# Multi-layer mixer with stick-breaking, windowed and latent attention and gated projections

A Trainium2 kernel in Tile, and a series of changes to it. Each change is traced through the code, then its result is given.

The kernel streams weight chunks over the sync queue into `"ws"` tiles, splits each into a high and a low float32r part with ScalarE and VectorE, and multiplies by activations split the same way. In the first block `Group` forms two output tiles at once from seven products per pair of input tiles, with operands kept in `XS`, and `expand` interleaves the last products of one group with the next. Side work such as gates, pooling windows and the per-head `stick` attention runs as generators that are resumed against a modelled clock between groups of matmuls. Nearly all activations live in 544-column tiles of the tag `"u"`, and head outputs and gates are spilled to DRAM and reloaded. Tile's dependencies order the engines and return a tile's slot after all of its accessors.

## The inputs

The reference program's inputs, by name, type and shape:

~~~text
x: float32 [1, 512, 2048]
meta_tokens: float32 [16, 2048]
norm_gain: float32 [1, 2048]
w_in: float32 [1, 2048, 10240]
pool_w: float32 [1, 4, 256, 256]
pool_scale: float32 [1, 1024]
w_attn_up: float32 [1, 1024, 2048]
w_pool_up: float32 [1, 1024, 2048]
w_out: float32 [1, 2048, 2048]
final_gain: float32 [2048]
attn_norm_g_2: float32 [2, 2048]
w_in_2: float32 [2, 2048, 4032]
swa_sinks_2: float32 [2, 16]
q_a_norm_g_2: float32 [2, 384]
kv_a_norm_g_2: float32 [2, 256]
w_q_b_2: float32 [2, 384, 1536]
w_kv_b_2: float32 [2, 256, 2048]
w_out_2: float32 [2, 2048, 2048]
final_norm_g_2: float32 [2048]
~~~

## The kernel

This version passes the check below. Parts that the changes do not touch are left out, as marked.

~~~python
import numpy as np
import concourse.bass as bass
import concourse.tile as tile
from concourse import mybir
F32 = mybir.dt.float32
F32R = mybir.dt.float32r
AF = mybir.ActivationFunctionType
ALU = mybir.AluOpType
AX = mybir.AxisListType
PSUM = bass.MemoryType.PSUM
DRAM = bass.MemoryType.DRAM
P = 128
D = 2048
KT = D // P
S = 512
META = 16
NT = S + META
EPS = 1e-6
CH = 1024
STAGE_BUFS = 4
H_BUFS = 3
L_BUFS = 3
AHEAD = 2
U_BUFS = 81
HALF = META + S // 2
UW = 2 * HALF
EVEN_ODD = [*range(0, KT, 2), *range(1, KT, 2)]
SIDE_BANKS = 4
STEP = 4000
C_ID, C_MASK, C_TRI, C_END = 0, 128, 256, 384
L_COS, L_SIN, L_D, L_END = 0, 512, 1024, 1536
V_NG, V_FG, V_G0, V_G1, V_FG2, V_PS, V_QA, V_KV, V_SK, V_END = 0, 16, 32, 48, 64, 80, 88, 94, 98, 130
ZC0 = [0, 112, 240, 368, 496]
ZW = [512, 400, 272, 144, 16]
ZN = [128, 128, 128, 128, 16]
def mmcost(n):
    return max(108.0, 216.0 * n / 512)
class Unit:
    def __init__(self, chunks, body):
        self.chunks = chunks
        self.body = body
class Job:
    def __init__(self, load=None, src=None, frees=(), half=False):
        self.load, self.src, self.frees, self.half = load, src or self, frees, half
        self.after = self.later = ()
        self.tile = None
        self.w = load.shape[-1] if load is not None else src.w
class Flush:
    def __init__(self, unit):
        self.unit = unit
class Group:
    def __init__(self, blocks, X, evacs, cols, meta=0):
        self.b, self.X, self.evacs, self.cols, self.meta = blocks, X, evacs, cols, meta
class K:
    def __init__(self, nc, tc, ins, out):
        self.nc, self.tc, self.i, self.out = nc, tc, ins, out
        self.clock = 0.0
        self.gens = []
        self.side_live = 0
        self.hold = None
        self.held = []
    def U(self, name, dt=F32):
        return self.up.tile([P, UW], dt, tag="u", name=name)
    def UR(self, name):
        return self.U(name, F32R)
    def small(self, name):
        return self.smp.tile([P, 4], F32, tag="sm", name=name)
    def bank(self, name):
        return self.pp.tile([P, 512], F32, tag="b", name=name)
    def side_bank(self, name):
        self.side_live += 1
        return self.bank(name)
    def done(self, n=1):
        self.side_live -= n
    def start(self, gen, ready=0.0):
        g = [gen, self.clock + ready, 0, False]
        self.gens.append(g)
        return g
    def advance(self, g):
        try:
            cost, delay, need = next(g[0])
            self.clock += cost
            g[1] = self.clock + delay
# ... lines 84 to 93 left out
    def need(self, *gs):
        for g in gs:
            while not g[3]:
                if self.side_live + g[2] > SIDE_BANKS:
                    others = [x for x in self.gens if x is not g]
                    self.advance(others[0])
                else:
                    self.advance(g)
    def run(self, plan):
        plan = self.expand(plan)
        self.jobs = []
        for u in plan:
            if isinstance(u, Unit):
                for c in u.chunks:
                    if not isinstance(c, Job):
                        c = Job(load=c[0], half=True) if isinstance(c, tuple) else Job(load=c)
                        c.frees = (c,)
                    self.jobs.append(c)
# ... lines 112 to 114 left out
        for u in plan:
            if isinstance(u, Unit):
                for cost in u.body():
                    self.clock += cost
# ... lines 119 to 122 left out
    def fetch(self, n):
        while self.di < min(n, len(self.jobs)):
            j = self.jobs[self.di]
            if j.load is not None:
                if self.raw >= STAGE_BUFS:
                    break
                self.raw += 1
                t = j.tile = self.wp.tile([P, CH], F32, tag="ws", bufs=STAGE_BUFS, name="ws")
                cuts = [0, 256, j.w] if self.di == 0 else [0, j.w]
                for a, b in zip(cuts, cuts[1:]):
                    self.nc.sync.dma_start(t[:, a:b], j.load[:, a:b])
            self.di += 1
    def ahead(self, n):
        n = min(n, len(self.jobs))
        while self.si < n:
# ... lines 138 to 142 left out
            h = self.wp.tile([P, CH], F32R, tag="wh", bufs=H_BUFS, name="wh")
            if j.half:
                h3 = h.rearrange("p (k c) -> p k c", c=P)
                t3 = t[:, :w].rearrange("p (k c) -> p k c", c=64)
                self.nc.scalar.copy(h3[:, :, :64], t3)
                self.nc.vector.tensor_tensor(h3[:, :, 64:], t3, h3[:, :, :64].bitcast(F32), ALU.subtract)
                l = None
            else:
                l = self.wp.tile([P, CH], F32R, tag="wl", bufs=L_BUFS, name="wl")
                cuts = [0, 256, w] if self.si == 0 else [0, w]
                for a, b in zip(cuts, cuts[1:]):
                    self.nc.scalar.copy(h[:, a:b], t[:, a:b])
                    self.nc.vector.tensor_tensor(l[:, a:b], t[:, a:b], h[:, a:b].bitcast(F32), ALU.subtract)
                    if self.si == 0 and a == 0:
# ... lines 157 to 161 left out
            for x, y in late:
                self.nc.gpsimd.dma_start(x.tile[:, :w], y, accum_op=ALU.add)
            self.si += 1
    def chunk(self):
        self.ahead(self.ci + 1 + AHEAD)
        self.fetch(self.si + STAGE_BUFS)
        w = self.split_w.pop(self.ci)
        self.ci += 1
        return w
    def expand(self, plan):
        out, left, mid = [], [], []
        for n, u in enumerate(plan):
            if isinstance(u, Group):
                p1, p2, q5, p3, p6, p7, q4 = self.products(u)
                x3, x7, x4 = [[x] for x in left] or ([], [], [])
                out += [p1, *x3, *x7, *mid, p2, q5, *x4, p6]
                left, mid = [p3, p7, q4], []
            elif isinstance(u, Flush):
                p3, p7, q4 = left
                out += [p3, p7, u.unit, q4]
                left = []
            elif left and isinstance(u, Unit):
                mid.append(u)
            else:
                out.append(u)
        return out
    def products(self, g):
        nc = self.nc
        b11, b21, b12, b22 = g.b
        st = {}
        lo, mid, hi = g.cols
        lom = lo - g.meta
        p1, p2, p6, p3 = Job(load=b11), Job(load=b21), Job(load=b22), Job(load=b12)
        q5, p7, q4 = Job(src=p1), Job(src=p3, frees=(p3,)), Job(src=p1, frees=(p1,))
        p2.frees = (p2,)
        p3.frees = (p6,)
        p6.src, p3.src = p1, p6
        p1.later = ((p1, b12),)
        q5.after = ((p1, p6),)
        p6.later = ((p3, b22), (p1, b21))
        job = {"p1": p1, "p2": p2, "p3": p3, "q5": q5, "p6": p6, "p7": p7, "q4": q4}
        def product(key, op, region, first, after):
            c0, c1 = (mid, hi) if op in ("A22", "S1", "S3") else (lom if key in ("p1", "p2", "p3", "p6") else lo, mid)
            def body():
                wh, wl = self.chunk()
                if first:
                    st[region] = self.bank("g" + region)
                o = st[region][:, c0 - lom:c1 - lom] if c0 < mid else st[region][:, lo - lom:mid - lom]
                mm = nc.tensor.matmul
                nj = len(g.X)
                for part in range(2):
                    for n in range(nj):
                        xh, xl, oh, ol = g.X[n][op]
                        xh, xl = xh[:, oh + c0:oh + c1], xl[:, ol + c0:ol + c1]
                        sl = slice(n * P, n * P + P)
                        if part == 0:
                            mm(o, wh[:, sl], xh, start=first and n == 0, stop=False, skip_group_check=True)
                            mm(o, wh[:, sl], xl, start=False, stop=False, skip_group_check=True)
                        else:
                            mm(o, wl[:, sl], xh, start=False, stop=n == nj - 1, skip_group_check=True)
                        if n % 4 == 3 or part == 0 and n % 2:
                            yield 4 * 118
                after(st[region])
            return Unit([job[key]], body)
        wide = slice(0, mid - lom)
        one, two = slice(lom, mid), slice(mid, hi)
        main = slice(lo - lom, mid - lom)
        def after1(a):
            st["y0"], st["y1"] = self.U("y0"), self.U("y1")
            nc.scalar.copy(st["y0"][:, two], a[:, main])
            if g.meta:
                nc.scalar.copy(st["y0"][:, hi:hi + g.meta], a[:, :g.meta])
        def after2(a):
            nc.scalar.copy(st["y0"][:, one], a[:, wide])
        def after5(c):
            nc.vector.tensor_tensor(st["y1"][:, two], c[:, main], st["y0"][:, two], ALU.subtract)
        def after6(b):
            y = st["y1"]
            nc.vector.tensor_tensor(y[:, lo:mid], b[:, main], st["y0"][:, two], ALU.add)
            if g.meta:
                nc.vector.tensor_tensor(y[:, lom:lo], b[:, :g.meta], st["y0"][:, hi:hi + g.meta], ALU.add)
        def after3(c):
            v = st["y1"][:, one]
            nc.vector.tensor_tensor(v, c[:, wide], v, ALU.subtract)
# ... lines 246 to 249 left out
        def after4(b):
            nc.vector.tensor_tensor(st["y0"][:, two], b[:, main], st["y0"][:, two], ALU.add)
            g.evacs[0](st["y0"])
        return (product("p1", "A11", "a", True, after1), product("p2", "A12", "a", False, after2),
                product("q5", "S1", "c", True, after5), product("p3", "S4", "c", False, after3),
                product("p6", "S2", "b", True, after6), product("p7", "S3", "b", False, after7),
                product("q4", "A22", "b", False, after4))
    def mm3(self, out, a, b, start, stop, skip=False):
        (ah, al), (bh, bl) = a, b
        mm = self.nc.tensor.matmul
        mm(out, ah, bh, start=start, stop=False, skip_group_check=skip)
        mm(out, ah, bl, start=False, stop=False, skip_group_check=skip)
        mm(out, al, bh, start=False, stop=stop, skip_group_check=skip)
    def low(self, l, src, h, eng=None):
        (eng or self.nc.vector).tensor_tensor(l, src, h.bitcast(F32), ALU.subtract)
    def split(self, h, l, src, eng=None):
        self.nc.scalar.copy(h, src)
        self.low(l, src, h, eng)
# ... lines 268 to 298 left out
    def release(self):
# ... lines 300 to 303 left out
        self.held.clear()
    def unit(self, src, rhs, evac, ntok=S, lo=0, kts=None, pre=None):
        nk = src.shape[-1] // P
        kts = kts or list(range(nk))
        chunks = [src[:, c:min(c + CH, nk * P)] for c in range(0, nk * P, CH)]
        def body():
            if pre:
                pre()
            if ntok <= 512:
                b = self.bank("pm")
                outs = [(b[:, :ntok], lo, lo + ntok)]
            else:
                h = ntok // 2
                b = [self.bank("pm"), self.bank("pm2")]
                outs = [(b[0][:, :h], lo, lo + h), (b[1][:, :h], lo + h, lo + ntok)]
            for c in range(len(chunks)):
                w = self.chunk()
                yield from self.gemm(w, kts[c * 8:c * 8 + 8], rhs, outs, c == 0, c == len(chunks) - 1)
            self.evacuate(evac, b)
# ... lines 323 to 325 left out
        def body():
            bs = [self.bank("pm") for _ in srcs]
            for c in range(2):
                for n, b in enumerate(bs):
                    w = self.chunk()
                    yield from self.gemm(w, kts[c * 8:c * 8 + 8], rhs, [(b[:, :S], lo, lo + S)], c == 0, c == 1)
                    if c == 1:
                        self.evacuate(evacs[n], b)
# ... lines 334 to 367 left out
    def halves(self, acc, n):
        h, l = self.UR("ach"), self.UR("acl")
        self.split(h[:, :n], l[:, :n], acc[:, :n])
        return [h, l]
# ... lines 372 to 384 left out
    def build(self):
        nc, tc, i = self.nc, self.tc, self.i
        with tc.tile_pool(name="cst", bufs=1) as cp, tc.tile_pool(name="wp", bufs=1, reuse_waits="tile") as self.wp, \
                tc.tile_pool(name="up", bufs=U_BUFS, reuse_waits="tile") as self.up, \
                tc.tile_pool(name="smp", bufs=16, reuse_waits="tile") as self.smp, \
                tc.tile_pool(name="pp", bufs=8, space=PSUM, reuse_waits="tile") as self.pp, \
                tc.tile_pool(name="dp", bufs=1, space=DRAM) as self.dp, tc.manual_schedule():
            nc.scalar.preload_act_table_set("natural_log_exp_and_others")
            self.vec = cp.tile([P, V_END], F32, name="vec")
            self.cst = cp.tile([P, C_TRI], F32, name="cst")
            self.ident = self.cst[:, C_ID:C_ID + P]
            self.maskneg = self.cst[:, C_MASK:C_MASK + P]
            self.ones = cp.tile([P, P], F32, name="ones")
            nc.vector.memset(self.ones, 1.0)
            self.trir = cp.tile([P, 2 * P], F32R, name="trir")
            self.rsb = cp.tile([P, NT], F32, name="rsb")
            self.v4 = [cp.tile([16, 2, P], F32R, name=f"v4_{n}") for n in range(2)]
            self.xs = [self.dp.tile([KT, P, S], F32, name=f"xs{n}") for n in range(2)]
            self.smd = self.dp.tile([2 * KT, P, S], F32, name="smd")
            self.oad = [self.dp.tile([8, P, S], F32, name=f"oad{n}") for n in range(2)]
            self.opd = [self.dp.tile([8, P, S], F32, name=f"opd{n}") for n in range(2)]
# ... lines 406 to 410 left out
    def vcol(self, base, n):
        return self.vec[:, base + n:base + n + 1]
    def block1(self, plan):
# ... lines 414 to 460 left out
        def build(xts):
            for j in range(KT // 2):
# ... lines 463 to 474 left out
                self.split(h[:, :NT], l[:, :NT], a[:, :NT])
                s4 = self.UR("s4")
                self.split(s4[:, :HALF], s4[:, HALF:], b[:, :HALF])
                b3.append(b)
                X0, X1 = self.X[2 * j], self.X[2 * j + 1]
# ... lines 480 to 483 left out
        def build3():
            self.need(st["build"])
            for j, b in enumerate(b3):
                h, l = self.X[2 * j]
                c = slice(HALF, NT)
                self.split(h[:, c], l[:, c], b[:, c])
            self.X.clear()
        X = self.X
        XS = self.XS = []
        b3 = []
        hd = [dict() for _ in range(8)]
        self.oa, self.op = [None] * 8, [None] * 8
        def wt(n):
            return i["w_in"][n]
        def rs_mult(y, c=1.0, lo=META):
            nc.vector.scalar_tensor_tensor(y[:, lo:NT], y[:, lo:NT], c, self.rsb[:, lo:NT], ALU.mult, ALU.mult)
        def gate_gen(y, done):
            yield 0, 0, 0
            e, p = self.U("sg"), y[:, META:NT]
            nc.vector.tensor_scalar(e[:, :S], p, -80.0, None, ALU.max)
            yield 0, 1500, 0
# ... lines 505 to 509 left out
            yield 0, 1500, 0
            nc.gpsimd.tensor_tensor(e[:, :S], p, e[:, :S], ALU.mult)
            done(e)
        def ev_gate(d, key):
            def f(y):
                rs_mult(y)
                d["g", key] = self.start(gate_gen(y, lambda e: d.__setitem__(key, e)), 1500)
            return f
        def split_gen(y, lo, done, eng=None):
            yield 0, 0, 0
            h, l = self.UR("eh"), self.UR("el")
            nc.scalar.copy(h[:, :NT - lo], y[:, lo:NT])
            yield 0, 1000, 0
            self.low(l[:, :NT - lo], y[:, lo:NT], h[:, :NT - lo], eng)
            done((h, l))
        def ev_q(d):
            def f(y):
                rs_mult(y, P ** -0.5)
                d["gq"] = self.start(split_gen(y, META, lambda r: d.__setitem__("q", r)), 1500)
            return f
        def ev_k(d):
            def f(y):
                rs_mult(y, 1.0, 0)
                def done(r):
                    d["k"] = r
                    self.need(d["gq"])
                    d["gen"] = self.start(self.stick(d))
                self.start(split_gen(y, 0, done, nc.gpsimd), 1500)
            return f
        def ev_v(d):
            def f(y):
                rs_mult(y, 1.0, 0)
                d["v"] = y
            return f
        def group(n0, n1, evacs, meta=0):
            blocks = [i["w_in"][n][:, c:c + CH] for n in (n0, n1) for c in (0, CH)]
            return Group(blocks, XS, evacs, (META, HALF, NT), meta)
        def sig(n, p):
            self.start(sig_gen(n, p), 1500)
        def sig_gen(n, p):
            yield 0, 0, 0
            e = self.U("sg")
            nc.vector.tensor_scalar(e[:, :S], p, -80.0, None, ALU.max)
            yield 0, 1500, 0
            nc.scalar.activation(e[:, :S], e[:, :S], AF.Exp, scale=-1.0)
            yield 0, 500, 0
            nc.scalar.activation(e[:, :S], e[:, :S], AF.Ln, bias=1.0)
            yield 0, 500, 0
            nc.scalar.activation(e[:, :S], e[:, :S], AF.Exp, scale=-1.0)
            nc.scalar.dma_start(self.smd[n], e[:, :S])
        def ev_m(n):
            def f(b):
                p = self.U("p")
                nc.vector.tensor_tensor(p[:, :S], b, self.rsb[:, META:NT], ALU.mult)
                sig(n, p[:, :S])
            return f
        def sv_m(n):
            def f(y):
                rs_mult(y)
                sig(n, y[:, META:NT])
            return f
        us, gps, ug = {}, {}, {}
        def ev_u(t):
            def f(u):
                rs_mult(u, 1.0, 0)
                ug[t] = self.start(pool_gen(t, u), 1500)
            return f
        def pool_gen(t, u):
            yield 0, 0, 0
# ... lines 579 to 581 left out
            while k < w:
                nx = self.U("win")
                lo = META - w + 2 * k
                nc.gpsimd.tensor_tensor(nx[:, lo:NT], cur[:, lo:NT], cur[:, lo - k:NT - k], ALU.add)
                cur, k = nx, 2 * k
                yield 0, 1400, 0
            pl = self.U("pl")
            nc.vector.scalar_tensor_tensor(pl[:, :S], cur[:, META:NT], 1.0 / w, u[:, META:NT], ALU.mult, ALU.subtract)
            yield 0, 1000, 0
            h, l = self.UR("plh"), self.UR("pll")
            nc.scalar.copy(h[:, :S], pl[:, :S])
            yield 0, 1000, 0
            self.low(l[:, :S], pl[:, :S], h[:, :S])
            us[t] = (h, l)
        def spill_gen(t, src, dst):
            yield 0, 0, 0
            h, l = self.UR("sph"), self.UR("spl")
            nc.scalar.copy(h[:, :S], src[:, :S])
            nc.scalar.dma_start(dst[0][t], h[:, :S].bitcast(F32))
            yield 0, 1000, 0
            self.low(l[:, :S], src[:, :S], h[:, :S])
            yield 0, 1500, 0
            nc.scalar.dma_start(dst[1][t], l[:, :S].bitcast(F32))
        def mix(g):
            chunks = [i["w_pl"][g]]
            def body():
                w = self.chunk()
                self.need(ug.pop(2 * g), ug.pop(2 * g + 1), gps["g", 2 * g], gps["g", 2 * g + 1])
                rhs = [us.pop(2 * g), us.pop(2 * g + 1)]
                for e in range(2):
                    b = self.bank("pm")
                    yield from self.gemm(w, [0, 1], rhs, [(b, 0, S)], True, True, off=e * P, stride=2 * P)
                    t = 2 * g + e
                    o = self.U("opf")
                    nc.vector.scalar_tensor_tensor(o[:, :S], b, self.vcol(V_PS, t), gps.pop(t)[:, :S], ALU.mult, ALU.mult)
                    self.start(spill_gen(t, o, self.opd), 1500)
            return Unit(chunks, body)
        def reload(dst, src, ts):
            def f():
                for t in ts:
                    h, l = dst[t] = self.UR("rh"), self.UR("rl")
                    nc.sync.dma_start(h[:, :S].bitcast(F32), src[0][t])
                    nc.sync.dma_start(l[:, :S].bitcast(F32), src[1][t])
            return f
        self.spill_gen = spill_gen
        NP = 8
        plan.append(load)
        plan.append(self.pair_unit([wt(48), wt(49)], X, [ev_m(0), ev_m(1)], lo=META, kts=EVEN_ODD))
        for n in range(2, NP):
            plan.append(self.unit(wt(48 + n), X, ev_m(n), lo=META, kts=EVEN_ODD))
        plan.append(build3)
        def gate_group(n):
            return [group(48 + n, 49 + n, (sv_m(n), sv_m(n + 1)))]
        ms_ = iter(range(NP, 2 * KT, 2))
        rest = []
        for g in range(4):
            a, b = 2 * g, 2 * g + 1
            rest.append(gate_group(next(ms_)) + gate_group(next(ms_)))
            rest.append([group(32 + a, 33 + a, (ev_u(a), ev_u(b)), META),
                         group(40 + a, 41 + a, (ev_gate(gps, a), ev_gate(gps, b)))])
            if g == 3:
                rest[-1].append(reload(self.oa, self.oad, range(1)))
            rest[-1] += gate_group(next(ms_)) + ([mix(g)] if g < 3 else [])
        for h in range(8):
            d = hd[h]
            d["n"] = h
            plan.append(group(h, 24 + h, (ev_q(d), ev_gate(d, "gs"))))
            plan.append(group(8 + h, 16 + h, (ev_k(d), ev_v(d)), META))
            plan += rest[h]
        def attention_done():
            self.need(*list(self.gens))
            reload(self.oa, self.oad, range(1, 8))()
        plan.append(Flush(mix(3)))
        plan.append(XS.clear)
        plan.append(attention_done)
        merged = [None] * KT
        sm = {}
        def pre_s(base, n):
            def f():
                for j in ([0, 1] if n == 0 else [n + 1] if n + 1 < KT else []):
                    sm[base + j] = self.U("sm")
                    nc.sync.dma_start(sm[base + j][:, :S], self.smd[base + j])
            return f
        def ev_ya(n):
            def f(b):
                merged[n] = self.U("mg")
                nc.vector.tensor_tensor(merged[n][:, :S], b, sm.pop(n)[:, :S], ALU.mult)
            return f
        for n in range(KT):
            plan.append(self.unit(i["w_au"][n], self.oa, ev_ya(n), pre=pre_s(0, n)))
            if n in (3, 7):
                plan.append(reload(self.op, self.opd, range(n - 3, n + 1)))
        ms = []
        def ev_yp(n):
            def f(b):
                if n == 0:
                    self.oa.clear()
                t, mg = self.U("yp"), merged[n]
                nc.vector.tensor_tensor(t[:, :S], b, sm.pop(KT + n)[:, :S], ALU.mult)
                nc.vector.tensor_tensor(t[:, :S], t[:, :S], mg[:, :S], ALU.add)
                h, l = self.UR("mh"), self.UR("ml")
                self.split(h[:, :S], l[:, :S], t[:, :S])
                ms.append((h, l))
                merged[n] = None
            return f
        for n in range(KT):
            plan.append(self.unit(i["w_pu"][n], self.op, ev_yp(n), pre=pre_s(KT, n)))
        acc = {}
        def ev_out(n):
            def f(b):
                if n == 0:
                    self.op.clear()
                    acc[0], acc[1] = self.U("acc1"), self.U("acc2")
                xr, hs, fg = xres.pop(n), self.U("hs"), self.U("fgx")
                nc.vector.tensor_tensor(hs[:, :S], b, xr[:, :S], ALU.add)
                nc.scalar.activation(fg[:, :S], hs[:, :S], AF.Copy, scale=self.vcol(V_FG, n))
                nc.sync.dma_start(self.xs[0][n], fg[:, :S])
                h, l = self.UR("xh"), self.UR("xl")
                g = self.vcol(V_G0, n)
                nc.scalar.activation(h[:, :S], fg[:, :S], AF.Copy, scale=g)
                nc.vector.scalar_tensor_tensor(l[:, :S], fg[:, :S], g, h[:, :S].bitcast(F32), ALU.mult, ALU.subtract)
                for a, t in ((0, hs), (1, fg)):
                    sq = self.U("sq")
                    nc.scalar.activation(sq[:, :S], t[:, :S], AF.Square)
                    self.addto(acc[a], sq, S, n == 0)
                self.X.append((h, l))
            return f
        xres = {}
        def pre_x(n):
            def f():
                xres[n] = self.U("xr")
                nc.sync.dma_start(xres[n][:, :S], i["xT"][n][:, META:])
            return f
        for n in range(KT):
            plan.append(self.unit(i["w_out"][n], ms, ev_out(n), pre=pre_x(n)))
        def rms2():
            ms.clear()
            self.norm = self.hold = self.start(self.rms_both(acc))
        plan.append(rms2)
    def rms_both(self, acc):
# ... lines 722 to 726 left out
        for a, o, e in ((hs[0], ms, EPS), (hs[1], m2, None)):
            for ps, lo, hi in self.colsum(a, S, "pms", self.trir[:, P:]):
                if e:
                    nc.vector.tensor_scalar(o[:, :S], ps, -1.0 / D, e, ALU.mult, ALU.add)
                else:
                    nc.vector.tensor_scalar(o[:, :S], ps, -1.0 / D, None, ALU.mult)
                self.done()
        self.rs1 = self.U("rs1")[:, :S]
        yield from self.rsqrt(ms, self.rs1, S, 4 * mmcost(S))
        nc.vector.tensor_tensor(m2[:, :S], m2[:, :S], self.rs1, ALU.mult)
        nc.vector.tensor_tensor(m2[:, :S], m2[:, :S], self.rs1, ALU.mult)
        nc.vector.tensor_scalar(m2[:, :S], m2[:, :S], EPS, None, ALU.add)
        yield from self.rsqrt(m2, r2, S)
        nc.vector.tensor_tensor(self.rsb[:, :S], r2[:, :S], self.rs1, ALU.mult)
        acc.clear()
    def stick(self, d):
        nc = self.nc
        mm = nc.tensor.matmul
        q, k, v = d.pop("q"), d.pop("k"), d.pop("v")
        yield 0, 3000, 2
        self.need(d["g", "gs"])
        ps, p4 = self.side_bank("pv"), self.side_bank("pv4")
        for b in range(4):
            nc.tensor.transpose(ps[:, b * P:b * P + P], v[:, b * P:b * P + P], self.ident)
        nc.tensor.transpose(p4[:16, :P], v[:, 4 * P:NT], self.ident)
        vh, vl = self.UR("vh"), self.UR("vl")
        nc.scalar.copy(vh[:, :S], ps)
        self.low(vl[:, :S], ps, vh[:, :S])
        v4 = self.v4[d["n"] % 2]
        nc.scalar.copy(v4[:, 0], p4[:16, :P])
        self.low(v4[:, 1], p4[:16, :P], v4[:, 0])
        del v
        self.done(2)
        yield 5 * 109, 3000, 1
        z, sp, am, cum, spf, spa, af = {}, {}, {}, {}, {}, {}, {}
        rest = [self.UR("sph"), self.UR("spl")], [self.UR("ah"), self.UR("al")], [self.UR("ch"), self.UR("cl")]
        off = {2: 0, 3: 272, 4: 416}
        def place(which, b):
            if b >= 2:
                return [t[:ZN[b], off[b]:off[b] + ZW[b]] for t in rest[which]]
            return [t[:, :ZW[b]] for t in (self.UR("sh"), self.UR("sl"))]
        def mask(t, b):
            dw = min(112 if b == 0 else P, ZW[b])
            base = META if b == 0 else 0
            nc.gpsimd.affine_select(t[:ZN[b], :dw], t[:ZN[b], :dw], [[1, dw]], ALU.is_gt, 0.0, base=base, channel_multiplier=-1)
        def scores(b):
            nb, w, c0 = ZN[b], ZW[b], ZC0[b]
            z[b] = self.side_bank("z")
            o = z[b][:nb, :w]
            ks, qs = slice(b * P, b * P + nb), slice(c0, S)
            self.mm3(o, (k[0][:, ks], k[1][:, ks]), (q[0][:, qs], q[1][:, qs]), True, True, True)
            a = spa[b] = self.U("spa")[:nb, :w]
            nc.scalar.activation(a, o, AF.Abs)
            nc.scalar.activation(a, a, AF.Exp, scale=-1.0)
            nc.scalar.activation(a, a, AF.Ln, bias=1.0)
            return 3 * mmcost(w)
        def soft(b):
            nb, w = ZN[b], ZW[b]
            s = spf[b] = spa.pop(b)
            nc.vector.scalar_tensor_tensor(s, z[b][:nb, :w], 0.0, s, ALU.max, ALU.add)
            mask(s, b)
            return 0
        def halves(b):
            s = spf[b]
            sp[b] = place(0, b)
            self.split(sp[b][0], sp[b][1], s)
            if b == 4:
                cum[4] = sp[4]
            elif b:
                n2 = ZN[b + 1]
                nc.gpsimd.tensor_tensor(s[:n2, P:], s[:n2, P:], spf.pop(b + 1), ALU.add)
            return 0
        def later(b):
            cum[b] = place(2, b)
            self.split(cum[b][0], cum[b][1], spf[b])
            return 0
        def weights(b):
            nb, w = ZN[b], ZW[b]
            o = z.pop(b)
            c = 0
            parts = [(sp.pop(b), b, self.trir[:nb, :nb])]
            if b < 4:
                parts.insert(0, (cum.pop(b + 1), b + 1, self.trir[:ZN[b + 1], P:P + nb]))
# ... lines 810 to 817 left out
            nc.scalar.activation(a, o[:nb, :w], AF.Exp)
            self.done()
            mask(a, b)
            return c
        def probs(b):
            am[b] = place(1, b)
            self.split(am[b][0], am[b][1], af.pop(b))
            return 0
        W, Z = weights, scores
        for ops, need in (
            (((Z, 4), (Z, 3)), 1),
            (((soft, 4), (soft, 3), (Z, 2)), 1),
            (((halves, 4), (halves, 3), (soft, 2), (Z, 1)), 0),
            (((later, 3), (halves, 2), (soft, 1)), 0),
            (((later, 2), (halves, 1), (W, 4), (W, 3)), 1),
            (((later, 1), (Z, 0), (probs, 4), (probs, 3)), 0),
            (((W, 2), (soft, 0)), 0),
            (((W, 1), (halves, 0), (probs, 2)), 0),
            (((probs, 1),), 0),
            (((W, 0),), 0),
            (((probs, 0),), 1),
        ):
            c = 0
            for f, b in ops:
                c += f(b)
            yield c, STEP, need
        k = q = None
        yield 0, 1500, 1
        spf.clear()
        rest[0].clear()
        rest[2].clear()
        o = self.side_bank("o")
        c = 0
        for n, (x, y) in enumerate(((0, 0), (0, 1), (1, 0))):
            for b in range(5):
                vv = v4[:, x] if b == 4 else (vh, vl)[x][:, b * P:b * P + P]
                mm(o[:, ZC0[b]:S], vv, am[b][y], start=n == 0 and b == 0, stop=n == 2 and b == 4, skip_group_check=True)
                c += mmcost(ZW[b])
        t = self.U("of")
        nc.vector.tensor_tensor(t[:, :S], o, d.pop("gs")[:, :S], ALU.mult)
        self.done()
        yield c, 1500, 0
        yield from self.spill_gen(d["n"], t, self.oad)
    def layer(self, plan, l):
        nc, i = self.nc, self.i
        X = self.X
# ... lines 864 to 869 left out
        def scaled(b, name, c=1.0):
            rs_ready()
            t = self.U(name)
            nc.vector.scalar_tensor_tensor(t[:, :S], b, c, self.rsb[:, :S], ALU.mult, ALU.mult)
            return t
        def ev_ka(b):
            t = scaled(b, "kf")
            st["K"] = []
            for kv in range(2):
                hh, ll = self.UR("khh"), self.UR("kll")
                src = t[64 * kv:64 * kv + 64, :S]
                own, oth = slice(64 * kv, 64 * kv + 64), slice(64 - 64 * kv, 128 - 64 * kv)
                nc.scalar.copy(hh[own, :S], src)
                nc.scalar.copy(hh[oth, :S], src)
                self.low(ll[own, :S], src, hh[own, :S])
                self.low(ll[oth, :S], src, hh[own, :S])
                st["K"].append((hh, ll))
        def ev_va(b):
            st["gv"] = self.start(va_gen(scaled(b, "vf")))
        def va_gen(t):
            yield 0, 8000, 1
            ps = self.side_bank("pvt")
            for n in range(4):
                nc.tensor.transpose(ps[:, n * P:n * P + P], t[:, n * P:n * P + P], self.ident)
            p3 = ps.rearrange("p (a c) -> p a c", a=4)
            st["V"] = []
            for kv in range(2):
                h = self.UR("vh")
                h3 = h[:, :S].rearrange("p (a c) -> p a c", a=4)
                src = p3[:, :, 64 * kv:64 * kv + 64]
                nc.scalar.copy(h3[:, :, :64], src)
                self.low(h3[:, :, 64:], src, h3[:, :, :64])
                st["V"].append(h)
            self.done()
            yield 4 * 109, 0, 0
        def stack(t):
            sa, sb = self.UR("sa"), self.UR("sb")
            nc.scalar.copy(sa[:64, :S], t[:64, :S])
            nc.scalar.copy(sb[64:, :S], t[64:, :S])
            self.low(sa[64:, :S], t[:64, :S], sa[:64, :S])
            self.low(sb[:64, :S], t[64:, :S], sb[64:, :S])
            return sa, sb
        qs = {}
        self.ya = ya = []
        def ev_qa(n):
            def f(b):
                qs[n] = stack(scaled(b, "qf", 64 ** -0.5))
            return f
        def gate(b):
            p, gs = scaled(b, "p"), self.U("gs")
            e = self.sigmoid_of(p[:, :S])
            nc.gpsimd.tensor_tensor(gs[:, :S], p[:, :S], e[:, :S], ALU.mult)
            return gs
        def ev_ga(n):
            def f(b):
                self.need(st["gv"])
                self.swa_last = self.start(self.swa(l, n, qs.pop(n), gate(b), st["K"][n // 4], st["V"][n // 4], ya), 3000)
            return f
        def constants(**which):
            def f():
                for name, c in which.items():
                    t = self.U("lc")
                    nc.sync.dma_start(t[:, :S], i["lay"][:, c:c + S])
                    setattr(self, name, t)
# ... lines 934 to 943 left out
            def f(b):
                t = scaled(b, "cf")
                if n == 0:
                    accs[key] = self.U("cacc")
                sq = self.U("sq")
                nc.scalar.activation(sq[:, :S], t[:, :S], AF.Square)
                self.addto(accs[key], sq, S, n == 0)
                cf[key].append(t)
                if last:
                    st["g" + key] = self.start(norm_c(key))
# ... lines 954 to 983 left out
            def body():
                b = self.bank("pm")
                for c in range(2):
                    w = self.chunk()[0]
                    for n in range(8):
                        for p in range(2):
                            mm = nc.tensor.matmul
                            mm(b, w[:, n * P:n * P + P], X[8 * c + n][p][:, :S], start=c + n + p == 0, stop=c + n + p == 9)
                        yield 2 * mmcost(S)
                rs_ready()
                x, t = self.U("krf"), self.U("krt")
                nc.scalar.copy(t[:64, :S], b[64:])
                nc.vector.tensor_tensor(x[:64, :S], b[:64], t[:64, :S], ALU.add)
                nc.vector.tensor_tensor(x[:64, :S], x[:64, :S], self.rsb[:64, :S], ALU.mult)
                def use(r):
                    h, lo = self.UR("krh"), self.UR("krl")
                    nc.scalar.copy(h[:64, :S], r[:64, :S])
                    nc.scalar.copy(h[64:, :S], r[:64, :S])
                    self.low(lo[:64, :S], r[:64, :S], h[:64, :S])
                    self.low(lo[64:, :S], r[:64, :S], h[:64, :S])
                    st["KR"] = (h, lo)
                st["gr"] = self.start(rope(x, 64, use))
# ... lines 1006 to 1014 left out
            def f(b):
                gb[n] = gate(b)
# ... lines 1017 to 1023 left out
            def f(b):
                nc.scalar.copy(hh[:, :S], b)
                self.low(ll[:, :S], b, hh[:, :S])
# ... lines 1027 to 1041 left out
                def use(r):
                    d["qr"] = stack(r)
# ... lines 1044 to 1084 left out
            def f(b):
                xr = xres.pop(n)
                part[n] = self.U("part")
                nc.vector.tensor_tensor(part[n][:, :S], b, xr[:, :S], ALU.add)
# ... lines 1089 to 1091 left out
            def f():
                for j in ([0, 1] if n == 0 else [n + 1] if n + 1 < KT else []):
                    xr = xres[j] = self.U("xr")
                    nc.sync.dma_start(xr[:, :S], self.xs[l][j])
                    if l == 0:
                        nc.gpsimd.tensor_tensor(xr[:, :S], xr[:, :S], self.rs1, ALU.mult)
# ... lines 1098 to 1119 left out
            def f(b):
                if n == 0:
                    acc[0] = self.U("xacc")
                x = self.U("x1")
                nc.vector.tensor_tensor(x[:, :S], b, part.pop(n)[:, :S], ALU.add)
                sq = self.U("sq")
                nc.scalar.activation(sq[:, :S], x[:, :S], AF.Square)
                self.addto(acc[0], sq, S, n == 0)
                nc.sync.dma_start(self.xs[1][n], x[:, :S])
                h, lo = self.UR("xh"), self.UR("xl")
                g = self.vcol(V_G1, n)
                nc.scalar.activation(h[:, :S], x[:, :S], AF.Copy, scale=g)
                nc.vector.scalar_tensor_tensor(lo[:, :S], x[:, :S], g, h[:, :S].bitcast(F32), ALU.mult, ALU.subtract)
                X.append((h, lo))
# ... lines 1134 to 1137 left out
            def end():
                ybl.clear()
                self.norm = self.hold = self.start(self.rms_gen(acc.pop(0), S, D, self.rsb))
            plan.append(end)
            return
        H = S // 2
        NL = H_BUFS
        xg, kept, rests = {}, {}, []
        def ev_last(n, lo, hi):
            def f(b):
                if n == 0:
                    acc[0] = self.U("xacc")
                w = hi - lo
                x, sq = self.U("x2"), self.U("sq")
                nc.vector.tensor_tensor(x[:, :w], b[:, :w], part[n][:, lo:hi], ALU.add)
                def rest():
                    yield 0, 1200, 0
                    nc.scalar.activation(sq[:, :w], x[:, :w], AF.Square)
                    if n == 0:
                        nc.gpsimd.tensor_copy(acc[0][:, lo:hi], sq[:, :w])
                    elif n < KT - 1:
                        nc.gpsimd.tensor_tensor(acc[0][:, lo:hi], acc[0][:, lo:hi], sq[:, :w], ALU.add)
                    for t in range(lo // H, hi // H):
                        key = n // 2, t
                        if key not in xg:
                            xg[key] = self.U("xg")
                        c = t * H - lo
                        nc.scalar.activation(xg[key][:, n % 2 * H:n % 2 * H + H], x[:, c:c + H], AF.Copy, scale=self.vcol(V_FG2, n))
                rests.append(self.start(rest()))
                if n == KT - 1:
                    self.need(*rests)
                    g = self.start(finish(lo // H, [acc[0][:, lo:hi], sq]))
                    if hi == S:
                        self.need(g)
            return f
        def store(t, n, x):
            dst = self.out[2 * n:2 * n + 2].rearrange("a p c -> p a c")[:, :, t * H:t * H + H]
            (nc.sync, nc.scalar)[n % 2].dma_start(dst, x[:, :S].rearrange("p (a c) -> p a c", a=2))
# ... lines 1176 to 1192 left out
            def body():
                if not t:
                    kept[n] = self.chunk()
                b = self.bank("pm")
                yield from self.gemm(kept[n], range(8), ybl, [(b[:, :H], t * H, t * H + H)], True, True)
                ev_last(n, t * H, t * H + H)(b)
# ... lines 1199 to 1366 left out
def layouts(v):
    c = np.ascontiguousarray
    f = np.float32
    def coltiles(w, n):
        k = w.shape[0] // P
        return c(w[:, :n * P].reshape(k, P, n, P).transpose(2, 1, 0, 3).reshape(n, P, k * P))
    def cols(g):
        return g.reshape(-1, P).T
# ... lines 1375 to 1420 left out
    lay[:, L_COS:L_COS + S] = np.tile(cs, (4, 1))
# ... lines 1422 to 1424 left out
def kernel(**inputs):
# ... lines 1426 to 1429 left out
    ins = {n: nc.dram_tensor(n, t.shape, mybir.dt.from_np(t.dtype), kind="ExternalInput").ap() for n, t in arrays.items()}
    out = nc.dram_tensor("out", (KT, P, S), F32, kind="ExternalOutput").ap()
# ... lines 1432 to 1437 left out
~~~

## The check

Each version is built for the chip and then run in the instruction-level simulator with its race detector on. The run must end, and the outputs must be finite and agree with the reference within bounds. A version can fail by a data race (a PSUM bank conflict among them), a semaphore race, a deadlock, NaN or inf, wrong values, a read of memory that it has not written, or a refusal by the build. The simulator fills memory that was never written with NaN and refuses most reads of bytes that still belong to an earlier tile. Tile gives a tile its slot at its first write; tiles of one tag take their slots in the order in which the code first writes them, while other ready work may be reordered; a deadlock over slots is found when the kernel is built.

## Change 1, to the kernel above

~~~diff
--- before.py
+++ after.py
@@ -17,11 +17,11 @@
 NT = S + META
 EPS = 1e-6
 CH = 1024
-STAGE_BUFS = 4
+STAGE_BUFS = 6
 H_BUFS = 3
 L_BUFS = 3
 AHEAD = 2
-U_BUFS = 81
+U_BUFS = 77
 HALF = META + S // 2
 UW = 2 * HALF
 EVEN_ODD = [*range(0, KT, 2), *range(1, KT, 2)]
@@ -640,7 +640,7 @@
             rest.append([group(32 + a, 33 + a, (ev_u(a), ev_u(b)), META),
                          group(40 + a, 41 + a, (ev_gate(gps, a), ev_gate(gps, b)))])
             if g == 3:
-                rest[-1].append(reload(self.oa, self.oad, range(1)))
+                rest[-1].append(reload(self.oa, self.oad, range(4)))
             rest[-1] += gate_group(next(ms_)) + ([mix(g)] if g < 3 else [])
         for h in range(8):
             d = hd[h]
~~~

The change gives the weight staging six buffers instead of four, cuts the `"u"` pool from 81 slots to 77, and makes the early reload into `self.oa` cover entries 0 to 3, while `attention_done` still reloads 1 to 7. Two things are to be checked: whether the `"u"` tiles live around the early reload fit in 77 slots, and whether entries reloaded twice give back their first tiles.

`XS` keeps seven `"u"` tiles for each of eight pairs (four from `X0, X1`, then `h`, `l`, `s4`): 56, read until the last gate group. The early reload follows `p6` of the `gps` group, 48 yields of 472 after head 7's `ev_k`; the nine resumptions up to `(later, 3)` take 50. There the stick holds 12: q and k (4), `gs`, `vh`, `vl`, `sph`, `spl`, three `spa`. The pool channels hold 4, the open group 2, entry 0 of `self.oa` 2. That is 76; `ch` takes the 77th and `cl` finds none.

VectorE's queue stands at that `self.low`. Behind it wait the weights' low parts, so six `ws` tiles stay and products starve. `(Z, 0)`, last reader of q and k, stands behind those products. Windows, gates and groups need new tiles after `cl`.

Entries 1 to 3 do return their first tiles: `attention_done` replaces `dst[t]`, so only the load accesses them. Six returned slots leave the 76 unchanged.

Verdict: it deadlocks.

Result: the version deadlocked.

~~~text
DeadlockException: Deadlock detected!
Tile ws_10549 (needed by I-10550, InstDMACopy from kernel.py::133) is waiting for a slot of tag 'ws' (without tag= or offset=, a tile's tag is its name) of pool 'wp' (bufs=6); all of that tag's slots are held by ws_10062, ws_10176, ws_10309, ws_10361, ws_10458, ws_9828.
[cut]
~~~

## Change 2, to the kernel above

This one passes the check and is taken as given; a later change starts from it.

~~~diff
--- before.py
+++ after.py
@@ -17,16 +17,16 @@
 NT = S + META
 EPS = 1e-6
 CH = 1024
-STAGE_BUFS = 4
+STAGE_BUFS = 5
 H_BUFS = 3
 L_BUFS = 3
 AHEAD = 2
-U_BUFS = 81
+U_BUFS = 79
 HALF = META + S // 2
 UW = 2 * HALF
 EVEN_ODD = [*range(0, KT, 2), *range(1, KT, 2)]
 SIDE_BANKS = 4
-STEP = 4000
+STEP = 2500
 C_ID, C_MASK, C_TRI, C_END = 0, 128, 256, 384
 L_COS, L_SIN, L_D, L_END = 0, 512, 1024, 1536
 V_NG, V_FG, V_G0, V_G1, V_FG2, V_PS, V_QA, V_KV, V_SK, V_END = 0, 16, 32, 48, 64, 80, 88, 94, 98, 130
@@ -556,11 +556,11 @@
             nc.scalar.activation(e[:, :S], e[:, :S], AF.Ln, bias=1.0)
             yield 0, 500, 0
             nc.scalar.activation(e[:, :S], e[:, :S], AF.Exp, scale=-1.0)
-            nc.scalar.dma_start(self.smd[n], e[:, :S])
+            nc.sync.dma_start(self.smd[n], e[:, :S])
         def ev_m(n):
             def f(b):
                 p = self.U("p")
-                nc.vector.tensor_tensor(p[:, :S], b, self.rsb[:, META:NT], ALU.mult)
+                nc.vector.tensor_tensor(p[:, :S], b, self.rsb[:, META:], ALU.mult)
                 sig(n, p[:, :S])
             return f
         def sv_m(n):
@@ -597,11 +597,10 @@
             yield 0, 0, 0
             h, l = self.UR("sph"), self.UR("spl")
             nc.scalar.copy(h[:, :S], src[:, :S])
-            nc.scalar.dma_start(dst[0][t], h[:, :S].bitcast(F32))
+            nc.sync.dma_start(dst[0][t], h[:, :S].bitcast(F32))
             yield 0, 1000, 0
             self.low(l[:, :S], src[:, :S], h[:, :S])
-            yield 0, 1500, 0
-            nc.scalar.dma_start(dst[1][t], l[:, :S].bitcast(F32))
+            nc.sync.dma_start(dst[1][t], l[:, :S].bitcast(F32))
         def mix(g):
             chunks = [i["w_pl"][g]]
             def body():
@@ -636,21 +635,21 @@
         rest = []
         for g in range(4):
             a, b = 2 * g, 2 * g + 1
-            rest.append(gate_group(next(ms_)) + gate_group(next(ms_)))
-            rest.append([group(32 + a, 33 + a, (ev_u(a), ev_u(b)), META),
-                         group(40 + a, 41 + a, (ev_gate(gps, a), ev_gate(gps, b)))])
-            if g == 3:
-                rest[-1].append(reload(self.oa, self.oad, range(1)))
-            rest[-1] += gate_group(next(ms_)) + ([mix(g)] if g < 3 else [])
+            rest.append([group(32 + a, 33 + a, (ev_u(a), ev_u(b)), META)])
+            rest.append(gate_group(next(ms_)))
+            rest.append([group(40 + a, 41 + a, (ev_gate(gps, a), ev_gate(gps, b)))])
+            rest.append(gate_group(next(ms_)))
+            rest.append(gate_group(next(ms_)) + ([mix(g)] if g < 3 else []))
         for h in range(8):
             d = hd[h]
             d["n"] = h
             plan.append(group(h, 24 + h, (ev_q(d), ev_gate(d, "gs"))))
             plan.append(group(8 + h, 16 + h, (ev_k(d), ev_v(d)), META))
-            plan += rest[h]
+            for x in rest[h * 5 // 2:(h + 1) * 5 // 2]:
+                plan += x
         def attention_done():
             self.need(*list(self.gens))
-            reload(self.oa, self.oad, range(1, 8))()
+            reload(self.oa, self.oad, range(8))()
         plan.append(Flush(mix(3)))
         plan.append(XS.clear)
         plan.append(attention_done)
@@ -789,7 +788,7 @@
         def halves(b):
             s = spf[b]
             sp[b] = place(0, b)
-            self.split(sp[b][0], sp[b][1], s)
+            self.split(sp[b][0], sp[b][1], s, nc.gpsimd if b < 2 else None)
             if b == 4:
                 cum[4] = sp[4]
             elif b:
~~~

## Change 3, to the kernel above

~~~diff
--- before.py
+++ after.py
@@ -17,11 +17,11 @@
 NT = S + META
 EPS = 1e-6
 CH = 1024
-STAGE_BUFS = 4
+STAGE_BUFS = 6
 H_BUFS = 3
 L_BUFS = 3
 AHEAD = 2
-U_BUFS = 81
+U_BUFS = 77
 HALF = META + S // 2
 UW = 2 * HALF
 EVEN_ODD = [*range(0, KT, 2), *range(1, KT, 2)]
@@ -640,7 +640,7 @@
             rest.append([group(32 + a, 33 + a, (ev_u(a), ev_u(b)), META),
                          group(40 + a, 41 + a, (ev_gate(gps, a), ev_gate(gps, b)))])
             if g == 3:
-                rest[-1].append(reload(self.oa, self.oad, range(1)))
+                rest[-1].append(reload(self.oa, self.oad, range(4)))
             rest[-1] += gate_group(next(ms_)) + ([mix(g)] if g < 3 else [])
         for h in range(8):
             d = hd[h]
@@ -650,7 +650,7 @@
             plan += rest[h]
         def attention_done():
             self.need(*list(self.gens))
-            reload(self.oa, self.oad, range(1, 8))()
+            reload(self.oa, self.oad, range(4, 8))()
         plan.append(Flush(mix(3)))
         plan.append(XS.clear)
         plan.append(attention_done)
~~~

The change gives the weight staging six buffers, cuts the `"u"` pool to 77 slots, and splits the reload of `self.oa` into entries 0 to 3 early and 4 to 7 in `attention_done`. Two things are to be checked: whether eight early reload tiles fit in 77 slots beside the attention still running, and whether the spills of heads 0 to 3 into `self.oad` are issued before that reload.

`XS` keeps seven `"u"` tiles for each of eight pairs: 56. The reload follows `p6` of the `gps` group, eight products or 22656 after head 7's `ev_k`. Each delay is waited out in whole yields of 472: `(halves, 4)` comes 41 yields after that `ev_k`, the reload after 48 and `(later, 3)` after 50, so the stick holds q and k (4), `gs`, `vh`, `vl`, `sph`, `spl` and three `spa`: 12. Pool channels hold 4, `y0` and `y1` 2: 74. Entries 0 to 3 are loaded only here and read after `attention_done`, so all eight tiles must stay. `rh`, `rl`, `rh` fill 77, and entry 1's `rl` waits.

First writes of one tag keep code order, so `ch`, `cl`, the next window, gate and `y0` stand behind it. Without them the stick never reaches `(Z, 0)`, no group ends, `XS` stays and `attention_done` is never reached. The circle is closed.

The spills hold: head 3's stick has delays of 58000, and nineteen groups of 19824 lie between its `ev_k` and the reload.

Verdict: it deadlocks.

Result: the version deadlocked.

~~~text
DeadlockException: Deadlock detected!
Tile rl_10400 (needed by I-10402, InstDMACopy from kernel.py::624) is waiting for a slot of tag 'u' of pool 'up' (bufs=77); all of that tag's slots are held by eh_10085, eh_9855, el_10086, el_9856, plh_10372, pll_10373, rh_10395, rh_10399, rl_10396, s4_480, s4_538, s4_586, s4_645, s4_691, s4_734, s4_782, s4_827, sg_9730, sh_476, sh_534, sh_582, sh_641, sh_687, sh_730, sh_778, sh_823, sl_477, sl_535, sl_583, sl_642, sl_688, sl_731, sl_779, sl_824, spa_10216, spa_10278, spa_10344, sph_10198, spl_10199, vh_10156, vl_10157, win_10388, xh_136, xh_142, xh_146, xh_150, xh_154, xh_158, xh_162, xh_166, [cut]
If the tiles on a line above must be live at the same time, raise bufs= for their tag or give some of them another tag.
  line 1432, in kernel: with tile.TileContext(nc) as tc:
~~~

## Change 4, to the kernel above

~~~diff
--- before.py
+++ after.py
@@ -17,11 +17,11 @@
 NT = S + META
 EPS = 1e-6
 CH = 1024
-STAGE_BUFS = 4
+STAGE_BUFS = 6
 H_BUFS = 3
 L_BUFS = 3
 AHEAD = 2
-U_BUFS = 81
+U_BUFS = 77
 HALF = META + S // 2
 UW = 2 * HALF
 EVEN_ODD = [*range(0, KT, 2), *range(1, KT, 2)]
@@ -640,7 +640,7 @@
             rest.append([group(32 + a, 33 + a, (ev_u(a), ev_u(b)), META),
                          group(40 + a, 41 + a, (ev_gate(gps, a), ev_gate(gps, b)))])
             if g == 3:
-                rest[-1].append(reload(self.oa, self.oad, range(1)))
+                rest[-1].append(reload(self.oa, self.oad, range(6)))
             rest[-1] += gate_group(next(ms_)) + ([mix(g)] if g < 3 else [])
         for h in range(8):
             d = hd[h]
~~~

The change gives the weight staging six buffers, cuts the `"u"` pool to 77 slots, and widens the early reload into `self.oa` to entries 0 to 5, with `attention_done` still reloading 1 to 7. Two things are to be checked: whether heads 0 to 5 have issued their spills into `self.oad` by the early reload, and whether its twelve tiles fit in 77 slots beside the other live tiles.

A stick's delays, from `ev_k` to its second spill, sum to 58000. Between head 5's `ev_k` and the early reload lie ten groups of 7 × 2832 = 19824, so heads 0 to 5 have issued their spills into `self.oad`.

Of the twelve tiles, the ten of entries 1 to 5 have no reader, because `attention_done` replaces `dst[t]`; their slots return after the load. Entry 0 keeps 2. `XS` holds 56, seven for each of eight pairs. The reload comes 48 yields after head 7's `ev_k`, and its `(later, 3)` takes 50. There the stick holds 12: q and k (4), `gs`, `vh`, `vl`, `sph`, `spl`, three `spa`. Pool channels hold 4, `y0` and `y1` 2. That is 76; `ch` is the 77th and `cl` finds none.

VectorE's queue stands at that `self.low`, with the weights' low parts behind it, so six `ws` tiles stay and products starve. `(Z, 0)`, which would free q and k, stands behind those products; windows, gates and groups need tiles after `cl`.

Verdict: it deadlocks.

Result: the version deadlocked.

~~~text
DeadlockException: Deadlock detected!
Tile ws_10557 (needed by I-10558, InstDMACopy from kernel.py::133) is waiting for a slot of tag 'ws' (without tag= or offset=, a tile's tag is its name) of pool 'wp' (bufs=6); all of that tag's slots are held by ws_10062, ws_10176, ws_10309, ws_10361, ws_10466, ws_9828.
[cut]
~~~

## Change 5, on top of change 2

~~~diff
--- before.py
+++ after.py
@@ -21,12 +21,12 @@
 H_BUFS = 3
 L_BUFS = 3
 AHEAD = 2
-U_BUFS = 79
+U_BUFS = 77
 HALF = META + S // 2
 UW = 2 * HALF
 EVEN_ODD = [*range(0, KT, 2), *range(1, KT, 2)]
 SIDE_BANKS = 4
-STEP = 2500
+STEP = 3500
 C_ID, C_MASK, C_TRI, C_END = 0, 128, 256, 384
 L_COS, L_SIN, L_D, L_END = 0, 512, 1024, 1536
 V_NG, V_FG, V_G0, V_G1, V_FG2, V_PS, V_QA, V_KV, V_SK, V_END = 0, 16, 32, 48, 64, 80, 88, 94, 98, 130
@@ -560,7 +560,7 @@
         def ev_m(n):
             def f(b):
                 p = self.U("p")
-                nc.vector.tensor_tensor(p[:, :S], b, self.rsb[:, META:], ALU.mult)
+                nc.vector.tensor_tensor(p[:, :S], b, self.rsb[:, META:NT], ALU.mult)
                 sig(n, p[:, :S])
             return f
         def sv_m(n):
~~~

The change cuts the `"u"` pool from 79 slots to 77, lengthens `STEP` from 2500 to 3500, and writes the end of the `rsb` slice in `ev_m` as `NT`. Two things are to be checked: whether the tiles that `stick` holds over its longer steps fit in 77 slots with the rest, and whether overlapping heads at that pace still share `v4` and the side banks safely.

`XS` keeps seven `"u"` tiles for each of eight pairs: 56. Head 1's `ev_k` falls in the `gps` group, and its `(later, 3)` comes after delays of 1500, 1000, 3000, 3000 and 3 × 3500, 19000 in all. By 6 × 2832 = 16992 the next gate group has passed `q5` and holds `y0` and `y1`. Both `us` pairs wait for `mix(0)`, which stands after two gate groups: 4. The two `gps` gates hold at least 2. The stick holds q and k (4), `gs`, `vh`, `vl`, `sph`, `spl`, three `spa`: 12. That is 76; `ch` is the 77th and `cl` finds none.

`tc.manual_schedule()` keeps VectorE's instructions in the order written, and its queue stands at that `self.low`. The weights' low parts wait behind it, five `ws` tiles stay, and products starve, with `(Z, 0)` and `mix(0)` behind them. No slot returns.

`v4` and the side banks are safe: delays of 51000 end a stick before the next `ev_k`, at least four groups or 79296 later.

Verdict: it deadlocks.

Result: the version deadlocked.

~~~text
DeadlockException: Deadlock detected!
Tile cl_2777 (needed by I-2955, InstTensorTensor from kernel.py::264) is waiting for a slot of tag 'u' of pool 'up' (bufs=77); all of that tag's slots are held by ch_2776, eh_2433, eh_2660, el_2434, el_2661, plh_1770, plh_1897, pll_1771, pll_1898, s4_478, s4_536, s4_584, s4_643, s4_689, s4_734, s4_780, s4_825, sg_2308, sg_2826, sh_474, sh_532, sh_580, sh_639, sh_685, sh_730, sh_776, sh_821, sl_475, sl_533, sl_581, sl_640, sl_686, sl_731, sl_777, sl_822, spa_2790, spa_2850, spa_2907, sph_2772, spl_2773, vh_2732, vl_2733, xh_136, xh_142, xh_146, xh_150, xh_154, xh_158, xh_162, xh_166, xh_174, xh [cut]
[cut]
~~~
